# A change to a kernel

A Trainium2 kernel in raw Bass. Each change is traced through the code before it is run; then its result is given, and at the end why.

## The inputs

From the reference program:

~~~python
D_MODEL = 1024
BATCH = 1
SEQ = 256
DEPTH = 1
CHUNK = 64
Q_BLOCK = 128
EPS = 1e-6
CONV_WIDTH = D_MODEL
CONV_K = 3
N_HEADS = D_MODEL // 128
QK_NOPE = 128
QK_ROPE = 64
QK_HEAD = QK_NOPE + QK_ROPE
V_HEAD = D_MODEL // N_HEADS
Q_LORA = (3 * D_MODEL) // 8
KV_LORA = D_MODEL // 4
ROPE_BASE = 10000.0
COL_SIZES = (CONV_WIDTH, CONV_WIDTH, CONV_WIDTH, Q_LORA, KV_LORA, QK_ROPE, D_MODEL, D_MODEL)
D_IN_ALL = sum(COL_SIZES)
COL_SPLITS = tuple(int(v) for v in np.cumsum(COL_SIZES)[:-1])
N_GROUPS = 4
EXPERTS_PER_GROUP = 8
N_EXPERTS = N_GROUPS * EXPERTS_PER_GROUP
TOP_K = 2
D_EXPERT = D_MODEL // 4
kernel_name = 'hybrid_conv_mla_hmoe_block'
_drawn_inputs = setup_inputs
def setup_inputs(seed: int = 0) -> dict:
    key = jax.random.key(seed)
    ks = jax.random.split(key, 24)
    f32 = jnp.float32
    nrm = lambda k, shape, s: jax.random.normal(k, shape, f32) * s
    L = DEPTH
    x = jax.random.normal(ks[0], (BATCH, SEQ, D_MODEL), f32)
    c = jax.random.normal(ks[1], (BATCH, D_MODEL), f32)
    offsets = jax.random.randint(ks[2], (BATCH, 1), 0, 4096, dtype=jnp.int32)
    positions = (offsets + jnp.arange(SEQ, dtype=jnp.int32)[None, :]).astype(jnp.int32)
    return {
        'x': x,
        'c': c,
        'positions': positions,
        'w_ada': nrm(ks[3], (L, D_MODEL, 6 * D_MODEL), D_MODEL ** -0.5),
        'b_ada': nrm(ks[4], (L, 6 * D_MODEL), 0.01),
        'norm1_g': 1.0 + nrm(ks[5], (L, D_MODEL), 0.02),
        'w_in': nrm(ks[6], (L, D_MODEL, D_IN_ALL), D_MODEL ** -0.5),
        'conv_w': nrm(ks[7], (L, CONV_K, CONV_WIDTH), CONV_K ** -0.5),
        'q_a_norm_g': 1.0 + nrm(ks[8], (L, Q_LORA), 0.02),
        'w_q_b': nrm(ks[9], (L, Q_LORA, N_HEADS * QK_HEAD), Q_LORA ** -0.5),
        'kv_a_norm_g': 1.0 + nrm(ks[10], (L, KV_LORA), 0.02),
        'w_kv_b': nrm(ks[11], (L, KV_LORA, N_HEADS * (QK_NOPE + V_HEAD)), KV_LORA ** -0.5),
        'q_norm_g': 1.0 + nrm(ks[12], (L, QK_HEAD), 0.02),
        'k_norm_g': 1.0 + nrm(ks[13], (L, QK_HEAD), 0.02),
        'w_o': nrm(ks[14], (L, D_MODEL, D_MODEL), D_MODEL ** -0.5),
        'norm2_g': 1.0 + nrm(ks[15], (L, D_MODEL), 0.02),
        'w_router_group': nrm(ks[16], (L, D_MODEL, N_GROUPS), D_MODEL ** -0.5),
        'b_router_group': nrm(ks[17], (L, N_GROUPS), 0.01),
        'w_router_expert': nrm(ks[18], (L, D_MODEL, N_EXPERTS), D_MODEL ** -0.5),
        'b_router_expert': nrm(ks[19], (L, N_EXPERTS), 0.01),
        'w_exp_gate': nrm(ks[20], (L, N_GROUPS, EXPERTS_PER_GROUP, D_MODEL, D_EXPERT), D_MODEL ** -0.5),
        'w_exp_up': nrm(ks[21], (L, N_GROUPS, EXPERTS_PER_GROUP, D_MODEL, D_EXPERT), D_MODEL ** -0.5),
        'w_exp_down': nrm(ks[22], (L, N_GROUPS, EXPERTS_PER_GROUP, D_EXPERT, D_MODEL), D_EXPERT ** -0.5),
    }
def setup_inputs(seed=0):
    import zlib
    import numpy as np
    out = dict(_drawn_inputs(seed))
    spreads = {}
    factors = {'q_a_norm_g': 8.0,
     'kv_a_norm_g': 8.0,
     'q_norm_g': 8.0,
     'k_norm_g': 8.0,
     'b_router_group': 24.895,
     'b_router_expert': 19.973,
     'norm2_g': 4.406}
    for name, (base, spread) in spreads.items():
        noise = np.random.default_rng([zlib.crc32(name.encode()), seed]).standard_normal(out[name].shape)
        drawn = base * np.exp(spread * noise) if base else spread * noise
        out[name] = __import__('jax').numpy.asarray(drawn.astype(out[name].dtype))
    for name, factor in factors.items():
        out[name] = (out[name] * factor).astype(out[name].dtype)
    return out
~~~

## The kernel

This version passes the check below. Parts that the changes do not touch are left out, as marked.

~~~python
from contextlib import ExitStack
import concourse.bass as bass
from concourse import mybir
F32 = mybir.dt.float32
I32 = mybir.dt.int32
U32 = mybir.dt.uint32
F32R = mybir.dt.float32r
ACT = mybir.ActivationFunctionType
ALU = mybir.AluOpType
AX_X = mybir.AxisListType.X
PI = 3.14159265358979
P = 128
D = 1024
T = 256
KT = D // P
TT = T // P
HEADS = 8
NOPE, ROPE = 128, 64
QK = NOPE + ROPE
QL, KVL = 384, 256
GROUPS, PER_GROUP = 4, 8
EXPERTS = GROUPS * PER_GROUP
FF = 256
SLOTS = 2 * T
WIN = 32
EPS = 1e-6
LOW = -1.0e30
# ... lines 28 to 36 stand in the diff
        out[name] = (at, width)
        at += width
    return out, at
# ... lines 40 to 45 stand in the diff
LAT_TILES_ALL = LAT_TILES + 1
LAT_PART = 2 * LAT_TILES_ALL * P
CONV_COLS = KT * 5 * P
# ... lines 49 to 51 left out
MIX_COLS = (WQR_AT + 3 * 2 * ROPE, WQR_AT)
CONV_TILE = KT * P
SMALL_W_COLS = MIX_COLS[0] - CONV_COLS
# ... lines 55 to 69 stand in the diff
WO_EARLY = KT * EARLY * P
WORK = 1552 + 2 * 2048
MAGIC = 1.5 * 2.0 ** 23
def block_kernel(nc, xT_d, pos_d, small_d, const_d, ada_d, lat_d, mix_even_d, mix_odd_d, wo_d, ex_d, out_d):
    with ExitStack() as ctx:
        def sb(name, shape, dt=F32):
            return ctx.enter_context(nc.sbuf_tensor(name, shape, dt))
        def sem(name):
            return ctx.enter_context(nc.semaphore(name))
        ps = ctx.enter_context(nc.psum_tensor("ps", [P, 8, 512], F32))
        wex = sb("wex", [P, BIG_COLS])
# ... lines 81 to 89 stand in the diff
        xT = sb("xT", [P, KT, T])
        act2 = sb("act2", [P, 2 * KT, T])
# ... lines 92 to 112 stand in the diff
            a = work_at[0]
            work_at[0] += cols
# ... lines 115 to 144 left out
        sel_both = piece(4 * WIN).rearrange("p (c t n) -> p c t n", c=2, t=TT)
        rows_sb = piece(T)
        xw = piece(KT * WIN).rearrange("p (k n) -> p k n", k=KT)
# ... lines 148 to 154 stand in the diff
        lg = piece(72).rearrange("p (t n) -> p t n", t=TT)
        g_work = piece(4 * 8).rearrange("p (a t n) -> p a t n", a=4, t=TT)
# ... lines 157 to 172 left out
        def place_gu(place, k):
            if place == SPLIT:
                half, at = (split_head, split_tail)[k // (KT // 2)], k % (KT // 2)
                return half[:, 2 * FF * at:2 * FF * (at + 1)]
            return (ex_place[place] if place < SPLIT else last_gu)[:, 2 * FF * k:2 * FF * (k + 1)]
        last_down = xT.rearrange("p m n -> p (m n)")
# ... lines 179 to 187 stand in the diff
        def co(name, parts=P):
            a, w = CONST[name]
# ... lines 190 to 195 stand in the diff
        wo_end_landed, wo_late_landed, early_done = sem("wo_end_landed"), sem("wo_late_landed"), sem("early_done")
# ... lines 197 to 201 left out
        ada_done = sem("ada_done")
        gu_landed = [sem(f"gu_landed{s}") for s in range(EX_SLOTS)]
        down_landed = [sem(f"down_landed{s}") for s in range(EX_SLOTS)]
# ... lines 205 to 213 left out
        qk_ready, qr_ready, v_ready = sem("qk_ready"), sem("qr_ready"), sem("v_ready")
        sq_ready, sq_joined, v_copied, qx_ready = sem("sq_ready"), sem("sq_joined"), sem("v_copied"), sem("qx_ready")
# ... lines 216 to 229 left out
        w_tok_ready, slot_tok_ready, spread_ready, spread_copied = sem("w_tok_ready"), sem("slot_tok_ready"), sem("spread_ready"), sem("spread_copied")
        scale_in = sem("scale_in")
        sq_sums_copied = sem("sq_sums_copied")
        bank_done, residual_in = sem("bank_done"), sem("residual_in")
        ada_copied, ada_turned = sem("ada_copied"), sem("ada_turned")
        mod_ready = sem("mod_ready")
        xw_ready, gu_ready, gu_copied, gu_turned = sem("xw_ready"), sem("gu_ready"), sem("gu_copied"), sem("gu_turned")
        silu_done, act_done, down_ready = sem("silu_done"), sem("act_done"), sem("down_ready")
        sel_pair, sel_ready, comb_half, comb_pair, comb_ready, pool_turn, pool_step = (sem("sel_pair"), sem("sel_ready"), sem("comb_half"), sem("comb_pair"), sem("comb_ready"), sem("pool_turn"), sem("pool_step"))
        rows_ready, rows_copied, rows_turned = sem("rows_ready"), sem("rows_copied"), sem("rows_turned")
        y_step, y_copied, combined = sem("y_step"), sem("y_copied"), sem("combined")
        out_even, out_odd, out_stored = sem("out_even"), sem("out_odd"), sem("out_stored")
# ... lines 242 to 246 left out
        def _(sp):
            sp.dma_start(small[:, 0:SMALL_FIRST], small_d[:, 0:SMALL_FIRST]).then_inc(small_landed, 16)
            sp.dma_start(xT[:], xT_d).then_inc(x_landed, 16)
# ... lines 250 to 252 left out
            def ada_half_load(n, half):
                at = slice(half * ADA_COLS // 2, (half + 1) * ADA_COLS // 2)
                sp.dma_start(ex_place[n][:, at], ada_d[n][:, at]).then_inc((ada_landed, ada_rest_landed)[half][n], 16)
            def gu_load(s, e):
                if s == SPLIT:
                    sp.dma_start(split_head, ex_d[e][:, 0:GU_COLS // 2]).then_inc(gu_landed[s], 16)
                    sp.dma_start(split_tail[:, 0:GU_COLS // 2], ex_d[e][:, GU_COLS // 2:GU_COLS]).then_inc(gu_landed[s], 16)
                else:
                    sp.dma_start((ex_place[s] if s < SPLIT else last_gu)[:, 0:GU_COLS], ex_d[e][:, 0:GU_COLS]).then_inc(gu_landed[s], 16)
            def gu_half_load(s, e, half):
                at = slice(half * GU_COLS // 2, (half + 1) * GU_COLS // 2)
# ... lines 264 to 270 stand in the diff
                sp.dma_start(split_tail, ex_d[e][:, GU_COLS // 2:]).then_inc(gu_landed[s], 16)
                sp.sem_inc(down_landed[s], 16)
            def head_load(s, e):
                sp.dma_start(split_head, ex_d[e][:, 0:GU_COLS // 2]).then_inc(gu_landed[s], 16)
            def whole_load(s, e):
                if s < SPLIT:
                    sp.dma_start(ex_place[s], ex_d[e]).then_inc(gu_landed[s], 16)
# ... lines 278 to 281 left out
                else:
                    gu_load(s, e)
                    down_load(s, e)
# ... lines 285 to 298 stand in the diff
            def tiles_load(h, first, count, landed):
                at = slice(first * CONV_TILE, (first + count) * CONV_TILE)
                sp.dma_start(conv_w[:, at], (mix_even_d, mix_odd_d)[h % 2][h // 2][:, at]).then_inc(landed, 16)
            def small_w_load(h):
                cols = MIX_COLS[h % 2] - CONV_COLS
                sp.dma_start(small_w[:, 0:cols], (mix_even_d, mix_odd_d)[h % 2][h // 2][:, CONV_COLS:]).then_inc(small_w_landed, 16)
            def wo_load(first, count, landed):
                at = slice(first * CONV_TILE, (first + count) * CONV_TILE)
                sp.dma_start(wo_early_w[:, at], wo_d[:, at]).then_inc(landed, 16)
            def pair_load(j, i):
                sp.dma_start(ada_pair[i % 2], ada_d[4 + j][:, i * ADA_PAIR:(i + 1) * ADA_PAIR]).then_inc(pair_landed[i % 2], 16)
# ... lines 310 to 313 left out
            sp.dma_start(small[:, SMALL_FIRST:], small_d[:, SMALL_FIRST:]).then_inc(router_landed, 16)
# ... lines 315 to 324 left out
            for c in range(HEADS):
# ... lines 326 to 332 left out
                if c + 1 < HEADS:
# ... lines 334 to 348 left out
                    else:
                        wo_load(2, 2, tiles23_landed)
                    sp.wait_ge(zgm_ready, c + 2)
                    if c + 2 < HEADS:
# ... lines 353 to 364 stand in the diff
            sp.wait_ge(early_done, 2)
            last_half_load(0)
# ... lines 367 to 377 stand in the diff
                    down_load(s, following)
                else:
# ... lines 380 to 389 stand in the diff
            for h in range(HEADS):
                half = slice(ROPE * (h % 2), ROPE * (h % 2 + 1))
# ... lines 392 to 397 stand in the diff
            nc.gpsimd.tensor_tensor(win_oh, win_oh, win_oh, ALU.mult).then_inc(pool_step, 1)
            pool.wait_ge(pool_step, 2)
            nc.gpsimd.tensor_scalar(win_oh, win_oh, float(WIN * WIN // 4), None, ALU.is_lt).then_inc(scale_in, 1)
            pool.wait_ge(spread_copied, 2)
            pool.sem_inc(comb_ready, 1)
            pool.sem_inc(comb_pair, 1)
            pool.wait_ge(table_ready, 1)
            with pool.Fori(0, windows_before(pool, EXPERTS)) as n:
                pool.wait_ge(comb_pair, n + 1)
                pool.wait_ge(comb_ready, n + 1)
                pool.sem_inc(pool_turn, 1)
                for c in range(2):
                    rows = slice(c * T, (c + 1) * T)
                    nc.gpsimd.tensor_scalar(comb_both[:, rows], slot_row[:, rows], lane_now, None, ALU.is_equal).then_inc(comb_half, 1)
                pool.wait_ge(comb_half, n * 2 + 2)
# ... lines 413 to 419 stand in the diff
            nc.scalar.activation(c_rep[:], sm("c").unsqueeze(2).broadcast_to([P, KT, WIN]), ACT.Silu).then_inc(c_ready, 1)
# ... lines 421 to 424 left out
            for a in range(2):
                nc.scalar.activation(merged[:, 4 * a:4 * a + 4, :], xT[:, 4 * a:4 * a + 4, :], ACT.Square).then_inc(xsq_ready, 1)
            act.wait_ge(xss_ready, 1)
            nc.scalar.activation(rms[:, 0:T], ps[:, 3, T:2 * T], ACT.Sqrt, bias=eps_1[:], scale=1.0 / (WIN * D)).then_inc(r1_ready, 1)
            for n in range(4):
                act.wait_ge(ada_done, n + 1)
                nc.scalar.copy(merged[:, n, 0:P], ps[:, (0, 5)[n % 2], 0:P]).then_inc(ada_copied, 1)
# ... lines 432 to 450 left out
            for h in range(HEADS):
# ... lines 452 to 479 left out
                nc.scalar.copy(pT, ps[:, 4, 0:P + T]).then_inc(pT_copied, 1)
            act.wait_ge(p_ready, HEADS)
            nc.scalar.activation(stat[:, 14:15], eps_1[:], ACT.Sqrt)
            for a in range(4):
                act.wait_ge(x2_ready, a + 1)
                nc.scalar.activation(x2_sq[a], xT[:, 2 * a:2 * a + 2, :], ACT.Square).then_inc(x2sq_ready, 1)
            act.wait_ge(lgt_ready, 1)
            nc.scalar.copy(sq_sums, ps[:, 7, 0:T]).then_inc(sq_sums_copied, 1)
            act.wait_ge(lg_ready, 1)
            nc.scalar.activation(rs_tok, ps[:, 6, 0:128].rearrange("p (t n) -> p t n", t=TT)[:, :, 36], ACT.Sqrt, bias=eps_1[:], scale=1.0 / D).then_inc(rs_ready, 1)
# ... lines 490 to 498 left out
            act.wait_ge(ediff_ready, 1)
# ... lines 500 to 511 stand in the diff
            with act.Fori(0, windows_before(act, EXPERTS)) as n:
                act.wait_ge(gu_turned, n + 1)
                nc.scalar.activation(silu_t, ps[:, 1, 0:2 * WIN], ACT.Silu).then_inc(silu_done, 1)
# ... lines 515 to 523 stand in the diff
                return nc.tensor.matmul(out, lhsT, rhs, start=start, stop=stop, **kw)
# ... lines 525 to 531 left out
            def ada_half(n, half):
# ... lines 533 to 536 left out
                if half == 1:
                    last.then_inc(ada_done, 1)
            def ada_turn(n):
                pe.wait_ge(ada_copied, n + 1)
                if n == 0:
                    pe.wait_ge(ident_landed, 16)
# ... lines 543 to 621 left out
            def project(m, k):
                w, at = (wo_early_w, EARLY * m + k) if k < EARLY else (wo_late_w, (HEADS - EARLY) * m + k - EARLY)
                return mm(ps[:, WO_BANK[m // 2], (m % 2) * T:(m % 2 + 1) * T], w[:, at * P:(at + 1) * P], merged[:, k, :], k == 0 and m % 2 == 0, k == KT - 1, skip_group_check=True)
            a0 = SMALL["w_router"][0]
            early = [(m, k) for m in range(8) for k in range(EARLY)]
            def project_early(count):
                for m, k in early[:count]:
                    at = EARLY * m + k
# ... lines 630 to 643 left out
            for h in range(HEADS):
# ... lines 645 to 679 left out
                mm(ps[:, 3, 0:T], ones[:], k_sq, True, True).then_inc(kss_ready, 1)
# ... lines 681 to 683 left out
                if h % 2 == 0:
                    pe.wait_ge(qx_ready, h // 2 + 1)
                    mm(ps[:, 1, T:2 * T], co("swap"), q_x, True, True).then_inc(swap_ready, 1)
# ... lines 687 to 697 left out
                mm(ps[:, 3, 0:P], q_r[rope, 0:P], k_r[rope, 0:P], False, True)
# ... lines 699 to 706 stand in the diff
                else:
                    project_early(8)
                if h < GATE_HEAD:
                    pe.wait_ge(ada_copied, h + 5)
                    nc.tensor.transpose(ps[:, 0, P:2 * P], ada_rows, ident).then_inc(ada_turned, 1)
# ... lines 712 to 725 left out
                nc.tensor.transpose(ps[:, 4, 2 * P:3 * P], probs[:, 2 * P:3 * P], ident).then_inc(pT_ready, 1)
# ... lines 727 to 731 left out
            pe.wait_ge(merged_ready, HEADS)
            for a in range(4):
                project(2 * a, HEADS - 1)
                project(2 * a + 1, HEADS - 1).then_inc(wo_ready, 1)
# ... lines 736 to 743 left out
            for a in range(4):
# ... lines 745 to 751 stand in the diff
                    g = (2 * a + i) % 4
                    last = mm(ps[g * WIN:(g + 1) * WIN, 7, 0:T], ones[:, 0:WIN], x2_sq[a][:, i, :], a < 2, a >= 2, skip_group_check=True)
# ... lines 754 to 756 left out
            for t in range(TT):
                mm(ps[:, 6, 64 * t:64 * t + 36], logits_t[:, t * P:(t + 1) * P], co("fold")[:, 0:36], True, True, skip_group_check=True)
            pe.wait_ge(sq_sums_copied, 1)
            for t in range(TT):
# ... lines 761 to 782 stand in the diff
                        last = mm(ps[:, bank, c * T + t * P:c * T + (t + 1) * P], columns[:, c, t:t + 1].broadcast_to([P, P]), ident, True, True)
                last.then_inc(spread_ready, 1)
            def gather(n):
                pe.wait_ge(sel_ready, n + 1)
                for t in range(TT):
                    for q in range(4):
                        last = mm(ps[q * WIN:(q + 1) * WIN, 3, 0:T], sel[:, t, :], h2_rows[:, t, q * T:(q + 1) * T], t == 0, t == TT - 1)
                last.then_inc(rows_ready, 1)
            def turn_rows(n):
# ... lines 792 to 808 stand in the diff
                return pe.Fori(pe.snap(bound_at, min_val=0, max_val=WINDOWS), pe.snap(bound, min_val=1, max_val=WINDOWS))
            def next_bound():
# ... lines 811 to 817 stand in the diff
                    for q in range(4):
# ... lines 819 to 835 stand in the diff
            pe.wait_ge(table_ready, 1)
            pe.reg_mov(bound_at, 0)
            pe.reg_load(bound_next, table[0:1, 1:2])
# ... lines 839 to 841 left out
            for a in range(4):
# ... lines 843 to 866 stand in the diff
            chain = [0, None]
            def step_value(k):
                return k if chain[1] is None else chain[1] + k
            def link(ins):
                chain[0] += 1
                ins.then_inc(dve_step, 1)
                dve.wait_ge(dve_step, step_value(chain[0]))
            v.memset(ones[:], 1.0).then_inc(setup_done, 1)
# ... lines 875 to 880 stand in the diff
            def angles(out, quarter):
# ... lines 882 to 915 left out
            link(v.tensor_scalar(posf, posf, co("inv_freq"), None, ALU.mult))
# ... lines 917 to 969 left out
            for h in range(HEADS):
# ... lines 971 to 996 left out
                else:
# ... lines 998 to 1000 left out
                    w_router = sm("w_router").rearrange("p (k n) -> p k n", k=KT)
                    v.tensor_tensor(w_router, w_router, a12[:, 1, :].unsqueeze(2).broadcast_to([P, KT, 36]), ALU.mult).then_inc(router_ready, 1)
                    v.tensor_tensor(turn_by, ident.unsqueeze(1).broadcast_to([P, KT, P]), a12[:, 1, :].unsqueeze(2).broadcast_to([P, KT, P]), ALU.mult).then_inc(router_ready, 1)
# ... lines 1004 to 1006 left out
                mask = co("mask")
# ... lines 1008 to 1016 left out
                if h < GATE_HEAD:
                    dve.wait_ge(ada_turned, h + 5)
                    v.tensor_tensor(mod[:, 4 * h + 16:4 * h + 20], ps[:, 0, P:2 * P].rearrange("p (a c) -> p a c", c=WIN)[:, :, 0:1].rearrange("p a c -> p (a c)"),
# ... lines 1020 to 1027 stand in the diff
                    v.tensor_tensor(sm("b_router"), sm("b_router"), ps[:, 1, 0:36], ALU.add).then_inc(bias_ready, 1)
                if h + 1 < HEADS:
# ... lines 1030 to 1034 left out
            dve.wait_ge(mod_ready, HEADS)
# ... lines 1036 to 1040 left out
            v.tensor_copy(slot_now, co("slot_no"))
            link(v.tensor_copy(lane_now, co("lane_no")))
# ... lines 1043 to 1047 left out
                last = v.scalar_tensor_tensor(lg[:, t, :], sm("b_router"), rs_tok[:, t:t + 1], ps[:, 6, 64 * t:64 * t + 36], ALU.mult, ALU.add)
# ... lines 1049 to 1066 left out
            v.tensor_tensor(g_work[:, 1], lg_g, top.unsqueeze(2).broadcast_to([P, TT, GROUPS]), ALU.subtract).then_inc(gdiff_ready, 1)
# ... lines 1068 to 1075 left out
            link(last)
            link(v.tensor_copy(best_no, best_at[:, :, 0:2].rearrange("p t c -> p c t")))
# ... lines 1078 to 1088 stand in the diff
            link(v.tensor_scalar(windows, ps[:, 1, 64:96], 1.0, 1.0 / WIN, ALU.max, ALU.mult))
            link(v.tensor_scalar(windows, windows, 0.5 - 0.5 / WIN, MAGIC, ALU.add, ALU.add))
            link(v.tensor_tensor_scan(upto_e[:, 1:E1 + 1], co("less_magic"), windows, 0.0, ALU.add, ALU.add))
# ... lines 1092 to 1106 left out
            v.tensor_tensor(lane_oh.rearrange("p a (b n) -> p a b n", b=2), lane_of.unsqueeze(2).unsqueeze(3).broadcast_to([P, 4, 2, WIN]),
                            co("slot_no").unsqueeze(1).unsqueeze(1).broadcast_to([P, 4, 2, WIN]), ALU.is_equal).then_inc(scale_in, 1)
# ... lines 1109 to 1123 left out
            dve.wait_ge(spread_copied, 2)
            with dve.Fori(0, windows_before(dve, EXPERTS)) as n:
                dve.wait_ge(gu_ready, n + 1)
                v.tensor_scalar(gu_sb, ps[:, 0, 0:P], row_scale[:, bass.ds(n, 1)], None, ALU.mult).then_inc(gu_copied, 1)
# ... lines 1128 to 1130 left out
                v.tensor_tensor(act_t, silu_t, ps[:, 1, 2 * WIN:4 * WIN], ALU.mult).then_inc(act_done, 1)
                dve.wait_ge(rows_turned, n + 2)
                v.tensor_tensor(xw_v, xw_ps, shift2, ALU.add).then_inc(xw_ready, 1)
                dve.wait_ge(sel_pair, n * 2 + 4)
# ... lines 1135 to 1149 stand in the diff
    def put(name, a):
        at, w = CONST[name]
        c[0:a.shape[0], at:at + w] = a
# ... lines 1153 to 1155 left out
    swap = np.zeros((ROPE, ROPE), np.float32)
# ... lines 1157 to 1164 left out
    mask = np.zeros((P, T), np.float32)
# ... lines 1166 to 1168 left out
    fold = np.zeros((P, 37), np.float32)
    for n in range(GROUPS + EXPERTS):
        fold[n, n] = fold[P // 2 + n, n] = 1.0
# ... lines 1172 to 1177 left out
def kernel(**inputs):
# ... lines 1179 to 1186 left out
    def kcols(w):
        return w.reshape(w.shape[0] // P, P, -1).transpose(1, 0, 2).reshape(P, -1)
    small = np.zeros((P, N_SMALL), np.float32)
# ... lines 1190 to 1199 stand in the diff
    put("g_qa", cols(a["q_a_norm_g"][0]))
    put("g_kva", cols(a["kv_a_norm_g"][0]))
    put("gq_nope", a["q_norm_g"][0, :NOPE, None])
    put("gk_nope", a["k_norm_g"][0, :NOPE, None])
    put("gq_rope", np.tile(a["q_norm_g"][0, NOPE:, None], (2, 1)))
    put("gk_rope", np.tile(a["k_norm_g"][0, NOPE:, None], (2, 1)))
# ... lines 1206 to 1215 left out
    for j in range(HEADS):
# ... lines 1217 to 1219 left out
        if j % 2 == 0:
            parts.append(kcols(np.concatenate([a["w_q_b"][0][:, i * QK + NOPE:(i + 1) * QK] for i in (j, j + 1)], axis=1)))
# ... lines 1222 to 1228 stand in the diff
    gate = a["w_exp_gate"][0].reshape(EXPERTS, KT, P, FF)
    up = a["w_exp_up"][0].reshape(EXPERTS, KT, P, FF)
    gate_up = np.concatenate([gate, up], axis=3).transpose(0, 2, 1, 3).reshape(EXPERTS, P, -1)
    down = a["w_exp_down"][0].reshape(EXPERTS, FF // P, P, D).transpose(0, 2, 1, 3).reshape(EXPERTS, P, -1)
    arrays = {
# ... lines 1234 to 1242 left out
        "ex": np.concatenate([gate_up, down], axis=2),
    }
# ... lines 1245 to 1252 stand in the diff
~~~

## The check

Each version is built for the chip and then run in the instruction-level simulator with its race detector on. The run must end, and the outputs must be finite and agree with the reference within bounds. A version can fail by a data race, a semaphore race, a deadlock, NaN or inf, wrong values, a read of memory that it has not written, or a refusal by the build. The simulator fills memory that was never written with NaN and refuses most reads of bytes that still belong to an earlier tile.

## Change 1, to the kernel above

~~~diff
--- before.py
+++ after.py
@@ -28,9 +28,9 @@
 CHUNK = 64
 SMALL_WIDTHS = (("b_ada", 48), ("g1", KT), ("g2", KT), ("c", KT), ("g_qa", 3), ("g_kva", 2),
                 ("gq_nope", 1), ("gk_nope", 1), ("gq_rope", 1), ("gk_rope", 1), ("conv", 3 * KT),
-                ("b_router", 36), ("w_router", KT * 36), ("gate_rows", T))
-CONST_WIDTHS = (("ident", P), ("before", P), ("swap", P), ("slot_no", WIN), ("window_mid", EXPERTS + 2 * T // WIN), ("lane_no", 1), ("mask", T),
-                ("group_no", GROUPS), ("less_magic", EXPERTS), ("fold", 37), ("inv_freq", 1))
+                ("b_router", 36), ("gate_rows", 2 * T), ("w_router", KT * 36))
+CONST_WIDTHS = (("swap", P), ("mask", T), ("before", P), ("slot_no", WIN), ("window_mid", EXPERTS + 2 * T // WIN), ("lane_no", 1),
+                ("group_no", GROUPS), ("less_magic", EXPERTS), ("fold", 37), ("inv_freq", 1), ("ident", P))
 def places(widths):
     at, out = 0, {}
     for name, width in widths:
@@ -40,6 +40,7 @@
 SMALL, N_SMALL = places(SMALL_WIDTHS)
 SMALL_FIRST = SMALL["b_router"][0]
 CONST, N_CONST = places(CONST_WIDTHS)
+IDENT_AT = CONST["ident"][0]
 ADA_ITEMS, ADA_TILES = 12, 4
 ADA_COLS = KT * ADA_TILES * P
 LAT_TILES = 5
@@ -55,15 +56,16 @@
 GU_COLS = 2 * KT * FF
 DOWN_COLS = (FF // P) * D
 EX_SLOTS = 8
-ROUNDS = 4
+ROUNDS = EXPERTS // EX_SLOTS
 OWN = 4
 SPLIT, LAST = 6, 7
-IN_ROUNDS = ROUNDS * LAST
 CHUNK_COLS = 2048
 CONV_AT = 16 * CHUNK_COLS
-ADA_AT = CONV_AT + CONV_COLS + SMALL_W_COLS
+ADA_SUM_AT = CONV_AT + CONV_COLS
 ADA_PAIR = 2 * ADA_TILES * P
-BIG_COLS = ADA_AT + 2 * ADA_PAIR + ADA_TILES * P
+BIG_COLS = CONV_AT + 4 * CHUNK_COLS
+ADA_AT = BIG_COLS - 2 * ADA_PAIR
+HALF = D // 2
 WINDOWS = EXPERTS + SLOTS // WIN
 GATE_HEAD = HEADS - 2
 EARLY = HEADS - 2
@@ -81,9 +83,12 @@
         ex_place = [wex[:, s * (GU_COLS + DOWN_COLS):(s + 1) * (GU_COLS + DOWN_COLS)] for s in range(OWN + 2)]
         last_gu = wex[:, (OWN + 2) * (GU_COLS + DOWN_COLS):(OWN + 2) * (GU_COLS + DOWN_COLS) + GU_COLS]
         conv_w = wex[:, CONV_AT:CONV_AT + CONV_COLS]
-        small_w = wex[:, CONV_AT + CONV_COLS:ADA_AT]
+        with nc.sbuf_tensor("small_w", [P, SMALL_W_COLS], F32) as small_w_tile:
+            small_w = small_w_tile[:]
+        pieces = sb("pieces", [P, 2 * HALF + T], F32R)
+        y_high, y_low, comb = pieces[:, 0:HALF], pieces[:, HALF:2 * HALF], pieces[:, 2 * HALF:]
         ada_pair = [wex[:, ADA_AT + i * ADA_PAIR:ADA_AT + (i + 1) * ADA_PAIR] for i in range(2)]
-        ada_sum = wex[:, ADA_AT + 2 * ADA_PAIR:ADA_AT + 2 * ADA_PAIR + ADA_TILES * P]
+        ada_sum = wex[:, ADA_SUM_AT:ADA_SUM_AT + ADA_TILES * P]
         lat_w = [ex_place[n][:, GU_COLS:GU_COLS + LAT_PART] for n in range(4)]
         wo_early_w = wex[:, CONV_AT:CONV_AT + WO_EARLY]
         wo_late_w = wex[:, ADA_AT:ADA_AT + 2 * ADA_PAIR]
@@ -92,21 +97,20 @@
         hT = act2[:, 0:KT, :]
         merged = act2[:, KT:2 * KT, :]
         h2_rows = merged.rearrange("p (t a) n -> p t (a n)", t=TT)
-        small = sb("small", [P, N_SMALL])
-        const = sb("const", [P, N_CONST])
+        tables = sb("tables", [P, N_SMALL + N_CONST])
+        small, const = tables[:, 0:N_SMALL], tables[:, N_SMALL:]
         ones = sb("ones", [P, P])
         eps_q = sb("eps_q", [P, 1])
         eps_1 = sb("eps_1", [P, 1])
         c_col = sb("c_col", [P, KT])
         mod = sb("mod", [P, 48])
         row_scale = sb("row_scale", [P, WINDOWS])
-        y_high, y_low, comb = (sb(n, [P, T], F32R) for n in ("y_high", "y_low", "comb"))
         zeros = sb("zeros", [P, 1])
         a12 = sb("a12", [P, 2, KT])
         trig = sb("trig", [P, 4 * T])
         cos_t, sin_t = trig[:, 0:T], trig[:, T:2 * T]
         k_rot, k_rope_sq = trig[:, 2 * T:3 * T], trig[:, 3 * T:4 * T]
-        slot_row, y_full = trig[:, 0:2 * T], trig[:, 2 * T:3 * T]
+        slot_row, y_full = trig[:, 0:2 * T], trig[:, 2 * T:]
         work = sb("work", [P, WORK])
         work_at = [0]
         def piece(cols, parts=P):
@@ -148,7 +152,7 @@
         gu_sb = piece(P)
         silu_t = piece(2 * WIN)
         act_t = piece(2 * WIN)
-        comb_both = wex[:, BIG_COLS - 2 * T:]
+        comb_both = tables[:, SMALL["w_router"][0]:SMALL["w_router"][0] + 2 * T]
         slot_now = piece(WIN)
         lane_now = piece(1)
         wins = piece(2 * EXPERTS + 1)
@@ -179,9 +183,9 @@
         def place_down(place):
             return ex_place[place][:, GU_COLS:] if place < SPLIT else split_tail[:, GU_COLS // 2:] if place == SPLIT else last_down
         def gu_value(place, use):
-            return use * 32 if place in (SPLIT, LAST) else use * 16 + 16 if place == OWN + 1 else use * 16
-        out_tiles = ex_place[0][:, 0:KT * T].rearrange("p (m n) -> p m n", m=KT)
-        table = sb("table", [1, EXPERTS + 1], I32)
+            return use * 32 if place == SPLIT else use * 16 + 16 if place == LAST else use * 16 + 16 if place == OWN + 1 else use * 16
+        out_tiles = ex_place[0][:, 0:TT * D].rearrange("p (q n) -> p q n", q=4)
+        table = sb("table", [1, EXPERTS + 2], I32)
         def sm(name, i=0, n=None, parts=P):
             a, w = SMALL[name]
             return small[0:parts, a + i:a + i + (n or w)]
@@ -190,6 +194,8 @@
             return const[0:parts, a:a + w]
         ident, before = co("ident"), co("before")
         gate_rows = sm("gate_rows")
+        def gate_half(c):
+            return slice(2 * WIN * c, 2 * WIN * (c + 1))
         x_landed, small_landed, const_landed, pos_landed = sem("x_landed"), sem("small_landed"), sem("const_landed"), sem("pos_landed")
         ident_landed, router_landed = sem("ident_landed"), sem("router_landed")
         tiles01_landed, tiles23_landed, tile4_landed, small_w_landed = sem("tiles01_landed"), sem("tiles23_landed"), sem("tile4_landed"), sem("small_w_landed")
@@ -264,7 +270,7 @@
                 sp.dma_start(ex_place[s][:, at], ex_d[e][:, at]).then_inc(gu_landed[s], 16)
             def last_half_load(half):
                 at = slice(half * GU_COLS // 2, (half + 1) * GU_COLS // 2)
-                sp.dma_start(last_gu[:, at], ex_d[IN_ROUNDS][:, at]).then_inc(gu_landed[LAST], 16)
+                sp.dma_start(last_gu[:, at], ex_d[LAST][:, at]).then_inc(gu_landed[LAST], 16)
             def down_load(s, e):
                 sp.dma_start(place_down(s), ex_d[e][:, GU_COLS:]).then_inc(down_landed[s], 16)
             def tail_load(s, e):
@@ -285,14 +291,14 @@
             def lat_load(n):
                 sp.dma_start(lat_w[n], lat_d[n]).then_inc(lat_landed[n], 16)
             ada_load(0)
-            sp.dma_start(ident, const_d[:, 0:P]).then_inc(ident_landed, 16)
+            sp.dma_start(ident, const_d[:, IDENT_AT:]).then_inc(ident_landed, 16)
             lat_load(0)
             ada_load(1)
             lat_load(1)
             ada_load(2)
             ada_half_load(3, 0)
             lat_load(2)
-            sp.dma_start(const[:, P:], const_d[:, P:]).then_inc(const_landed, 16)
+            sp.dma_start(const[:, 0:IDENT_AT], const_d[:, 0:IDENT_AT]).then_inc(const_landed, 16)
             sp.dma_start(posi, pos_d).then_inc(pos_landed, 16)
             ada_half_load(3, 1)
             lat_load(3)
@@ -353,12 +359,13 @@
                         tiles_load(c + 2, 4, 1, tile4_landed)
                     else:
                         wo_load(4, 1, tile4_landed)
-            wo_load(5, 1, wo_end_landed)
             sp.wait_ge(pair_summed, 4 * HEADS)
             sp.dma_start(wo_late_w, wo_d[:, WO_EARLY:]).then_inc(wo_late_landed, 16)
             head_load(SPLIT, SPLIT)
             sp.wait_ge(s_ready, HEADS)
             tail_load(SPLIT, SPLIT)
+            sp.wait_ge(ada_done, HEADS + 4)
+            wo_load(5, 1, wo_end_landed)
             sp.wait_ge(early_done, 1)
             sp.dma_start(ex_place[OWN + 1][:, GU_COLS // 2:], ex_d[OWN + 1][:, GU_COLS // 2:]).then_inc(gu_landed[OWN + 1], 16)
             sp.sem_inc(down_landed[OWN + 1], 16)
@@ -367,11 +374,11 @@
             sp.wait_ge(wo_ready, 4)
             last_half_load(1)
             sp.wait_ge(residual_in, 1)
-            down_load(LAST, IN_ROUNDS)
+            down_load(LAST, LAST)
             sp.wait_ge(table_ready, 1)
             def next_expert(s, e, following):
                 upto = windows_before(sp, e + 1)
-                if e < LAST or e >= EXPERTS - EX_SLOTS - 8:
+                if e < EX_SLOTS or e >= EXPERTS - 2 * EX_SLOTS:
                     sp.wait_ge(gu_ready, upto)
                     gu_load(s, following)
                     sp.wait_ge(down_ready, upto)
@@ -380,10 +387,10 @@
                     sp.wait_ge(down_ready, upto)
                     whole_load(s, following)
             for e in range(EXPERTS - EX_SLOTS):
-                next_expert(e % LAST, e, e + LAST + (e + LAST >= IN_ROUNDS))
+                next_expert(e % EX_SLOTS, e, e + EX_SLOTS)
             for q in (0, 2):
                 sp.wait_ge(out_even, q // 2 + 1)
-                sp.dma_start(out_d[q], out_tiles[:, 2 * q:2 * q + 2, :]).then_inc(out_stored, 16)
+                sp.dma_start(out_d[q], out_tiles[:, q, :]).then_inc(out_stored, 16)
             sp.wait_ge(out_stored, 16 * 4)
         @block.gpsimd
         def _(pool):
@@ -392,6 +399,10 @@
                 pool.wait_ge(sq_ready, h + 1)
                 nc.gpsimd.tensor_tensor(k_sq[0:ROPE, :], k_sq[0:ROPE, :], k_rope_sq[0:ROPE, :], ALU.add).then_inc(sq_joined, 1)
                 nc.gpsimd.tensor_tensor(q_sq[half, :], q_sq[half, :], qr_sq[half, :], ALU.add).then_inc(sq_joined, 1)
+            pool.wait_ge(sq_joined, 2 * HEADS)
+            pool.wait_ge(v_ready, HEADS)
+            nc.gpsimd.tensor_tensor(pieces[:, 0:2 * HALF], zeros[:].broadcast_to([P, 2 * HALF]), zeros[:].broadcast_to([P, 2 * HALF]), ALU.add).then_inc(y_copied, 1)
+            pool.wait_ge(y_copied, 1)
             pool.wait_ge(slot_tok_ready, 1)
             nc.gpsimd.tensor_tensor(win_oh, slot_tok.rearrange("p c t -> p (c t)").unsqueeze(2).broadcast_to([P, 4, WINDOWS]), co("window_mid").unsqueeze(1).broadcast_to([P, 4, WINDOWS]), ALU.subtract).then_inc(pool_step, 1)
             pool.wait_ge(pool_step, 1)
@@ -413,7 +424,7 @@
                 pool.sem_inc(pool_turn, 1)
                 nc.gpsimd.tensor_scalar(lane_now, lane_now, float(WIN), None, ALU.add).then_inc(comb_pair, 1)
                 pool.wait_ge(combined, n + 1)
-                nc.gpsimd.tensor_tensor(comb[:], comb_both[:, 0:T], comb_both[:, T:2 * T], ALU.add).then_inc(comb_ready, 1)
+                nc.gpsimd.tensor_tensor(comb, comb_both[:, 0:T], comb_both[:, T:2 * T], ALU.add).then_inc(comb_ready, 1)
         @block.scalar
         def _(act):
             act.wait_ge(small_landed, 16)
@@ -500,12 +511,12 @@
             for t in range(TT):
                 last = nc.scalar.activation(s_work[:, 6, t:t + 1], s_work[:, 5, t:t + 1], ACT.Exp, scale=r_tok[:, t:t + 1])
             last.then_inc(eexp_ready, 1)
-            act.wait_ge(spread_ready, 1)
-            nc.scalar.copy(slot_row, ps[:, 1, :]).then_inc(spread_copied, 1)
             act.wait_ge(w_tok_ready, 1)
             act.wait_ge(scale_in, 2)
             for a in range(4):
                 nc.scalar.mul(lane_oh[:, a, :], lane_oh[:, a, :], s_work[:, 8 + a // 2, a % 2:a % 2 + 1]).then_inc(scale_in, 1)
+            act.wait_ge(spread_ready, 1)
+            nc.scalar.copy(slot_row, ps[:, 1, :]).then_inc(spread_copied, 1)
             act.wait_ge(spread_ready, 2)
             nc.scalar.copy(row_scale[P // 2:, :], ps[P // 2:, 2, 0:WINDOWS]).then_inc(spread_copied, 1)
             act.wait_ge(table_ready, 1)
@@ -515,9 +526,9 @@
             for i in range(2):
                 q = 2 * i + 1
                 act.wait_ge(bank_done, q + 1)
-                nc.scalar.copy(out_tiles[:, 2 * q:2 * q + 2, :], ps[:, 4 + q, :].rearrange("p (m n) -> p m n", m=2)).then_inc(out_odd, 1)
+                nc.scalar.copy(out_tiles[:, q, :], ps[:, 4 + q, :]).then_inc(out_odd, 1)
                 act.wait_ge(out_odd, i + 1)
-                nc.scalar.dma_start(out_d[q], out_tiles[:, 2 * q:2 * q + 2, :]).then_inc(out_stored, 16)
+                nc.scalar.dma_start(out_d[q], out_tiles[:, q, :]).then_inc(out_stored, 16)
         @block.tensor
         def _(pe):
             def mm(out, lhsT, rhs, start, stop, **kw):
@@ -699,8 +710,12 @@
                 mm(ps[:, 3, P:P + T], q_n[:, P:T], k_n, True, False)
                 mm(ps[:, 3, P:P + T], q_r[rope, P:T], k_r[rope, :], False, True).then_inc(s_ready, 1)
                 pe.wait_ge(pair_summed, 4 * h + 4)
-                for q in range(4):
-                    last = mm(ps[q * WIN:(q + 1) * WIN, 0, 0:P], ones[:, 0:WIN], ada_sum[:, q * P:(q + 1) * P], True, True)
+                if h < GATE_HEAD:
+                    for q in range(4):
+                        last = mm(ps[q * WIN:(q + 1) * WIN, 0, 0:P], ones[:, 0:WIN], ada_sum[:, q * P:(q + 1) * P], True, True)
+                else:
+                    rows = gate_half(h - GATE_HEAD)
+                    last = mm(ps[rows, 0, :], ones[:, 0:2 * WIN], ada_sum, True, True)
                 last.then_inc(ada_done, 1)
                 if h + 1 < HEADS:
                     conv_tile(h + 1, 3, ps[:, 6, T:2 * T]).then_inc(zbg_ready, 1)
@@ -745,7 +760,7 @@
                 pe.wait_ge(x2_ready, a + 1)
                 for i in range(2):
                     k = 2 * a + i
-                    mm(ps[64 * i:64 * i + 64, 5, 0:T], small[:, a0 + 36 * k:a0 + 36 * k + 64], xT[:, k, :], a == 0, a == 3, skip_group_check=True)
+                    mm(ps[64 * i:64 * i + 64, 5, 0:T], tables[:, a0 + 36 * k:a0 + 36 * k + 64], xT[:, k, :], a == 0, a == 3, skip_group_check=True)
             for a in range(4):
                 pe.wait_ge(x2sq_ready, a + 1)
                 for i in range(2):
@@ -761,22 +776,22 @@
                 last = mm(ps[:, 6, 64 * t + 36:64 * t + 37], sq_sums[:, t * P:(t + 1) * P], co("fold")[:, 36:37], False, True, skip_group_check=True)
             last.then_inc(lg_ready, 1)
             turn_x2(13)
-            def open_with_residual(m):
-                return mm(ps[:, 4 + m // 2, (m % 2) * T:(m % 2 + 1) * T], ident, xT[:, m, :], m % 2 == 0, True, skip_group_check=True)
-            open_with_residual(2)
+            def open_with_residual(q):
+                t, c = q // 2, q % 2
+                for m in range(4):
+                    last = nc.tensor.matmul(ps[:, 4 + q, m * P:(m + 1) * P], xT[:, 4 * c + m, t * P:(t + 1) * P], ident,
+                                            start=m == 0, stop=True, is_transpose=True, skip_group_check=True)
+                return last
+            open_with_residual(1)
             pe.wait_ge(onehot_ready, 1)
             mm(ps[:, 1, 0:64], before, oh[:, 2].rearrange("p t n -> p (t n)"), True, False, skip_group_check=True)
             mm(ps[:, 1, 32:96].rearrange("p (a n) -> p a n", a=2), ones[:], oh[:, 2, 0, :].unsqueeze(1).broadcast_to([P, 2, EXPERTS]), False, False, skip_group_check=True)
             mm(ps[:, 1, 64:96], ones[:], oh[:, 2, 1, :], False, True, skip_group_check=True).then_inc(rank_ready, 1)
             open_with_residual(3)
-            open_with_residual(6)
-            open_with_residual(7)
             pe.wait_ge(lg_done, 1)
-            open_with_residual(4)
-            open_with_residual(5)
+            open_with_residual(2)
             pe.wait_ge(h2r_copied, 4)
-            open_with_residual(0)
-            open_with_residual(1).then_inc(residual_in, 1)
+            open_with_residual(0).then_inc(residual_in, 1)
             def spread(bank, columns):
                 for c in range(2):
                     for t in range(TT):
@@ -792,17 +807,15 @@
                 pe.wait_ge(rows_copied, n + 1)
                 nc.tensor.transpose(ps[:, 0, P:2 * P], rows_sb[:, 0:P], ident)
                 nc.tensor.transpose(ps[:, 0, 2 * P:3 * P], rows_sb[:, P:T], ident).then_inc(rows_turned, 1)
-            def combined_quarter(q, h):
-                for y in (y_low, y_high):
-                    last = mm(ps[:, 4 + q, h * T:(h + 1) * T], y[q * WIN:(q + 1) * WIN, h * P:(h + 1) * P], comb[q * WIN:(q + 1) * WIN, :],
-                              False, True, skip_group_check=True)
-                return last
+            def combine_half(t, y, c):
+                return mm(ps[:, 4 + 2 * t + c, :], comb[gate_half(c), t * P:(t + 1) * P], y[gate_half(c), :], False, True, skip_group_check=True)
             def combine(n):
                 pe.wait_ge(y_copied, n + 1)
                 pe.wait_ge(comb_ready, n + 1)
-                for h in range(2):
-                    for q in range(4):
-                        last = combined_quarter(q, h)
+                for t in range(TT):
+                    for y in (y_low, y_high):
+                        for c in range(2):
+                            last = combine_half(t, y, c)
                 last.then_inc(combined, 1)
             bound_at, bound, bound_next = pe.alloc_register("bound_at"), pe.alloc_register("bound"), pe.alloc_register("bound_next")
             def passes():
@@ -811,7 +824,7 @@
                 pe.reg_mov(bound_at, bound)
                 pe.reg_alu(bound, bound_next, 1, ALU.max)
             def window(place, use, n, following):
-                wdn = place_down(place).rearrange("p (f q c) -> p f q c", f=2, q=4)
+                wdn = place_down(place).rearrange("p (f c n) -> p f c n", f=2, c=2)
                 pe.wait_ge(gu_landed[place], gu_value(place, use))
                 pe.wait_ge(xw_ready, n + 1)
                 for k in range(KT):
@@ -819,17 +832,16 @@
                         last = mm(ps[q * WIN:(q + 1) * WIN, 0, 0:P], xw[:, k, :], place_gu(place, k)[:, q * P:(q + 1) * P], k == 0, k == KT - 1)
                 last.then_inc(gu_ready, 1)
                 gather(n + 1)
-                if following is not None:
-                    pe.reg_load(bound_next, table[0:1, bass.ds(following, 1)])
+                pe.reg_load(bound_next, table[0:1, bass.ds(following, 1)])
                 pe.wait_ge(gu_copied, n + 1)
                 nc.tensor.transpose(ps[:, 1, 0:P], gu_sb, ident).then_inc(gu_turned, 1)
                 combine(n)
                 turn_rows(n + 1)
                 pe.wait_ge(down_landed[place], use * 16)
                 pe.wait_ge(act_done, n + 1)
-                for f in range(2):
-                    for q in range(4):
-                        last = mm(ps[q * WIN:(q + 1) * WIN, 2, 0:T], act_t[:, f * WIN:(f + 1) * WIN], wdn[:, f, q, :], f == 0, f == 1)
+                for c in range(2):
+                    for f in range(2):
+                        last = mm(ps[(2 * c + f) * WIN:(2 * c + f + 1) * WIN, 2, :], act_t[:, f * WIN:(f + 1) * WIN], wdn[:, f, c, :], True, True)
                 last.then_inc(down_ready, 1)
             gather(0)
             spread(1, slot_tok)
@@ -843,24 +855,18 @@
                 last = mm(ps[P // 2:, 2, 0:WINDOWS], lane_oh[:, a, :], win_oh[:, a, :], a == 0, a == 3)
             last.then_inc(spread_ready, 1)
             with nc.Fori(0, ROUNDS, engines=[pe.engine], head_slot={pe.engine: 0}) as i:
-                for s in range(LAST):
+                for s in range(EX_SLOTS):
                     with passes() as n:
-                        window(s, i + 1, n, i * LAST + (s + 2))
+                        window(s, i + 1, n, i * EX_SLOTS + (s + 2))
                     next_bound()
-            for e in range(IN_ROUNDS, EXPERTS):
-                with passes() as n:
-                    if e == IN_ROUNDS:
-                        window(LAST, 1, n, e + 2)
-                    else:
-                        window(e - IN_ROUNDS - 1, ROUNDS + 1, n, e + 2 if e + 2 <= EXPERTS else None)
-                next_bound()
             at = pe.snap(bound_at, min_val=1, max_val=WINDOWS)
             pe.wait_ge(y_copied, at + 1)
             pe.wait_ge(comb_ready, at + 1)
-            for q in range(4):
-                for h in range(2):
-                    last = combined_quarter(q, h)
-                last.then_inc(bank_done, 1)
+            for t in range(TT):
+                combine_half(t, y_low, 0)
+                combine_half(t, y_low, 1)
+                combine_half(t, y_high, 0).then_inc(bank_done, 1)
+                combine_half(t, y_high, 1).then_inc(bank_done, 1)
         @block.vector
         def _(dve):
             v = nc.vector
@@ -875,6 +881,9 @@
             v.memset(eps_1[:], EPS).then_inc(setup_done, 1)
             v.memset(eps_q[:], EPS * QK).then_inc(setup_done, 1)
             v.memset(u, 0.0).then_inc(setup_done, 1)
+            v.memset(row_scale[0:P // 2, :], 1.0)
+            v.memset(zeros[:], 0.0)
+            v.memset(table[0:1, EXPERTS + 1:], 0)
             C1 = 6.28125
             C2 = 0.0019350051879882812
             C3 = 2 * 3.141592653589793 - C1 - C2
@@ -1020,8 +1029,8 @@
                                     sm("b_ada", 4 * h + 16, 4), ALU.add).then_inc(mod_ready, 1)
                 else:
                     dve.wait_ge(ada_done, h + 5)
-                    rows = gate_rows[:, (h - GATE_HEAD) * P:(h - GATE_HEAD + 1) * P]
-                    v.tensor_tensor(rows, rows, ps[:, 0, 0:P], ALU.add).then_inc(mod_ready, 1)
+                    rows = gate_half(h - GATE_HEAD)
+                    v.tensor_tensor(gate_rows[rows, :], gate_rows[rows, :], ps[rows, 0, :], ALU.add).then_inc(mod_ready, 1)
                 if h == 5:
                     dve.wait_ge(router_landed, 16)
                     dve.wait_ge(part_ready, 1)
@@ -1078,11 +1087,6 @@
             link(v.tensor_tensor(oh[:, 0:2], co("slot_no").unsqueeze(1).unsqueeze(1).broadcast_to([P, 2, TT, EXPERTS]), best_no.unsqueeze(3).broadcast_to([P, 2, TT, EXPERTS]), ALU.is_equal))
             v.tensor_tensor(oh[:, 2], oh[:, 0], oh[:, 1], ALU.add).then_inc(onehot_ready, 1)
             v.tensor_tensor(d_top, best[:, :, 1], best[:, :, 0], ALU.subtract).then_inc(ediff_ready, 1)
-            v.memset(row_scale[0:P // 2, :], 1.0)
-            link(v.memset(zeros[:], 0.0))
-            for y in (y_high, y_low, comb):
-                last = v.tensor_copy(y[:], zeros[:].broadcast_to([P, T]))
-            last.then_inc(y_copied, 1)
             dve.wait_ge(rank_ready, 1)
             E1 = EXPERTS
             windows, upto_e = wins[:, E1 + 1:2 * E1 + 1], wins[:, 0:E1 + 1]
@@ -1135,15 +1139,15 @@
                 select(n + 2)
                 dve.wait_ge(combined, n + 1)
                 dve.wait_ge(down_ready, n + 1)
-                v.tensor_tensor(y_full, ps[:, 2, 0:T], gate_rows, ALU.mult).then_inc(y_step, 1)
+                v.tensor_tensor(y_full, ps[:, 2, :], gate_rows, ALU.mult).then_inc(y_step, 1)
                 dve.wait_ge(y_step, n * 2 + 1)
-                v.tensor_copy(y_high[:], y_full).then_inc(y_step, 1)
+                v.tensor_copy(y_high, y_full).then_inc(y_step, 1)
                 dve.wait_ge(y_step, n * 2 + 2)
-                v.tensor_tensor(y_low[:], y_full, y_high[:].bitcast(F32), ALU.subtract).then_inc(y_copied, 1)
+                v.tensor_tensor(y_low, y_full, y_high.bitcast(F32), ALU.subtract).then_inc(y_copied, 1)
             for i in range(2):
                 q = 2 * i
                 dve.wait_ge(bank_done, q + 1)
-                v.tensor_copy(out_tiles[:, 2 * q:2 * q + 2, :], ps[:, 4 + q, :].rearrange("p (m n) -> p m n", m=2)).then_inc(out_even, 1)
+                v.tensor_copy(out_tiles[:, q, :], ps[:, 4 + q, :]).then_inc(out_even, 1)
 def constants():
     import numpy as np
     c = np.zeros((P, N_CONST), np.float32)
@@ -1190,10 +1194,8 @@
     def put(name, x):
         at, w = SMALL[name]
         small[0:x.shape[0], at:at + w] = x
-    gate_tiles = [2 * q + h for h in range(2) for q in range(4)]
     put("b_ada", cols(a["b_ada"][0]))
-    gate_b = a["b_ada"][0][5 * D:].reshape(4, 2 * P)
-    put("gate_rows", np.repeat(gate_b, WIN, axis=0))
+    put("gate_rows", np.repeat(a["b_ada"][0][5 * D:].reshape(2, HALF), 2 * WIN, axis=0))
     put("g1", cols(a["norm1_g"][0]))
     put("g2", cols(a["norm2_g"][0]))
     put("c", cols(a["c"][0]))
@@ -1222,7 +1224,6 @@
         mix.append(np.concatenate(parts, axis=1))
     wa = a["w_ada"][0]
     first = [np.concatenate([wa[:, n * 256:(n + 1) * 256], wa[:, D + n * 256:D + (n + 1) * 256]], axis=1) for n in range(4)]
-    wa = np.concatenate([wa[:, 0:5 * D]] + [wa[:, 5 * D + m * P:5 * D + (m + 1) * P] for m in gate_tiles], axis=1)
     ada = np.stack([kcols(w) for w in first] + [kcols(wa[:, n * 512:(n + 1) * 512]) for n in range(4, ADA_ITEMS)])
     wo = a["w_o"][0]
     wo = np.concatenate([tiles(wo[0:EARLY * P], 8), tiles(wo[EARLY * P:], 8)], axis=1)
@@ -1245,8 +1246,8 @@
     arrays = {"in_" + k: np.ascontiguousarray(v) for k, v in arrays.items()}
     nc = bacc.Bacc("TRN2", target_bir_lowering=False, num_devices=1, dynamic_dma_scratch_size=512)
     aps = [nc.dram_tensor(k, v.shape, mybir.dt.from_np(v.dtype), kind="ExternalInput").ap() for k, v in arrays.items()]
-    out = nc.dram_tensor("out_yT", (KT // 2, P, 2, T), F32, kind="ExternalOutput").ap()
+    out = nc.dram_tensor("out_y", (4, P, HALF), F32, kind="ExternalOutput").ap()
     block_kernel(nc, *aps, out)
     r = run(nc, [arrays], core_ids=[0])
-    y = np.asarray(r.results[0]["out_yT"]).transpose(0, 2, 1, 3)
-    return np.ascontiguousarray(y.reshape(D, T).T).reshape(1, T, D)
+    y = np.asarray(r.results[0]["out_y"]).reshape(TT, 2, P, HALF).transpose(0, 2, 1, 3)
+    return np.ascontiguousarray(y).reshape(1, T, D)
~~~

### Trace

1. Hunks in order.
- Tables: `gate_rows` grows to 512 columns and moves before `w_router`; `ident` moves last in `const`; `IDENT_AT` is new.
- Constants: `ROUNDS` = 4, `IN_ROUNDS` goes; `ADA_SUM_AT`, `BIG_COLS`, `ADA_AT`, `HALF` = 512.
- `small_w` becomes a tile in a closed `with`; `pieces` (F32R, 1280 columns) follows and holds `y_high`, `y_low`, `comb`; `ada_sum` moves.
- `small` and `const` become views of `tables`; `y_full` widens; `comb_both` moves into `tables`.
- `gu_value` for LAST; `out_tiles` shape; `table` gets 34 columns; `gate_half`.
- Sync: expert indices, constant loads, `wo_load(5, ...)` moved behind `ada_done`, output stores.
- GpSimd: zeroing of `pieces[:, 0:1024]` on `y_copied`; `comb` write.
- ScalarE: `slot_row` copy moved; output copies.
- TensorE: gate matmul into bank 0; router operand; transposed residual into banks 4 to 7; `combine`; down matmuls in bank 2; eight places per round; final `bank_done`.
- VectorE: three memsets moved or added at the start; `gate_rows` halves; zeroing block removed; `y_*` widths; output copy.
- Host: packing and output shape.

2. Layout of `wex`. `CONV_AT` = 32768, `CONV_COLS` = 5120, `BIG_COLS` = 40960, `ADA_AT` = 38912. `ada_sum` is 37888..38400 and `ada_pair` 38912..40960. `last_gu` is 6·6144 = 36864..40960, inside the tensor. `wo_early_w` has 8·6·128 = 6144 columns, 32768..38912, so tile 5 (37888..38912) covers `ada_sum`. The last reader of `ada_sum` is the matmul of h = 7; VectorE waits `ada_done, h + 5`, which gives 12 for h = 7. `sp.wait_ge(ada_done, HEADS + 4)` waits for 12 and so guards the load. TensorE's wait on `wo_end_landed` is left out, so a cycle there cannot be tested.

3. Router operand and `comb_both`. `SMALL_FIRST` = 105, `gate_rows` is 141..653, `w_router` 653..941. The operand for k = 7 reads 905..969, that is 28 columns into `swap`, loaded on `const_landed`; TensorE used `co("swap")` in the head loop. `comb_both` is 653..1165, covering `swap` (941..1069) and `mask` up to 1165. GpSimd's loop writes it only after `table_ready`, when both are spent. `before` starts at 1325 and is untouched.

4. `small_w` and `pieces`. The `with` closes at once, so `pieces` may be placed over those bytes. The last TensorE readers of `small_w` are left out. GpSimd zeroes only after `sq_joined` 16 and `v_ready` 8, which belong to head 7. No conflict shows in the printed lines.

5. The removed block. It was `for y in (y_high, y_low, comb): v.tensor_copy(y[:], zeros...)`, then `y_copied` +1. The replacement writes `pieces[:, 0:2 * HALF]`, columns 0..1024: `y_high` and `y_low` only. `comb` is columns 1024..1280. Who writes `comb` before `combine(0)`?

6. Writers and waits of `comb`.
- The only printed writer is `nc.gpsimd.tensor_tensor(comb, comb_both[:, 0:T], ...)`, behind `pool.wait_ge(combined, n + 1)`. On trip 0 it needs `combined` ≥ 1, which `combine(0)` itself raises.
- `combine(0)` waits `y_copied` ≥ 1, met by the zeroing, and `comb_ready` ≥ 1, met by `pool.sem_inc(comb_ready, 1)`, a bare increment that stands for no write.
- So `combine(0)` reads `comb[0:64, 0:128]` as its stationary operand before any write under that name. The GpSimd block is printed except lines 390 to 391, and no hunk adds a zeroing of `comb`.
- On later trips, n = 1 waits `comb_ready` 2, raised by the write of trip 0, and is sound.

7. What those bytes hold. `SMALL_W_COLS` depends on `WQR_AT`, whose lines are left out. If `pieces` lies over `small_w` and reaches column 1024 and beyond inside it, the bytes belong to the earlier tile and the simulator refuses the read. If they lie outside, they were never written and hold NaN. The design suggests reliance on finite weights times zero, which is the first case. In both cases the read is of bytes that `pieces` has not written, on every schedule.

8. The zeroing instruction. It reads `zeros`, now set by `v.memset(zeros[:], 0.0)` with no increment of its own. GpSimd reaches it after `v_ready` 8 and `sq_ready`, far downstream of later VectorE increments; the Trainium skill page "PSUM — Partial Sum Buffer" states that the VectorE queue is strict FIFO, which is issue order. Whether the waits carry the completion of the memset to GpSimd depends on lines left out, so a race report stays possible. The operands are in SBUF, legal for GpSimd. An F32R output from GpSimd already exists for `comb`; the stride-0 inputs are new, and the Trainium skill does not say whether they are refused.

9. Expert semaphores.
- LAST: two half loads give `gu_landed[7]` = 32 for use 1 = 1·16 + 16. Each later `gu_load` or `whole_load` adds one DMA: 48, 64, 80 match uses 2 to 4.
- `down_landed[7]` is 16 per use.
- SPLIT: head plus tail give 32, each `gu_load` adds 32.
- e runs 0..23, loading experts 8..31; e = 8..15 take `whole_load`.
- `following` peaks at 3·8 + 7 + 2 = 33, inside 34 columns, and column 33 is set to 0. It is unused after the loop, since `at` snaps `bound_at`.

10. Residual banks. `open_with_residual(q)` sets `start` on m = 0 only. The same PSUM page says an fp32 transpose sets the written-bits of its outputs, and a write without the first flag overwrites where bits are clear; m = 1..3 therefore overwrite and `combine_half` adds. Bank 5 (q = 1) and bank 7 (q = 3) open where they did, bank 6 after `lg_done`, bank 4 after `h2r_copied`. Index q = 2t + c matches the host's `reshape(TT, 2, P, HALF)`.

11. Down product. Bank 2 rows (2c + f)·32 hold part f of half c. `gate_half(c)` contracts over 64 rows, summing f, provided `comb` repeats its lanes per 32 rows, which the old per-quarter use needed too. `gate_rows` repeats each half over 64 rows, and `ada_sum` is in natural order now. Row tiles c = 0 and 1 write banks 4 + 2t and 5 + 2t, never the same bank. `bank_done` counts 1..4 follow banks 4, 5, 6, 7, matching the waits at q + 1.

12. ScalarE order. The muls wait `w_tok_ready` and `scale_in` 2 before the `slot_row` copy. If `w_tok_ready` depended on `spread_copied`, this would lock; those lines are left out, and the printed `spread_copied` waits on VectorE and GpSimd come after their `scale_in` increments.

13. Weighing. The certain fault is step 6: `combine(0)` reads `comb` before anything writes it, as the zeroing stops at column 1024. A race on `zeros` or on the reused bytes, and a build refusal of the new operands, are possible but not shown. The forecast is a refused read of bytes that `pieces` never wrote.

Verdict before the run: it reads memory that it has not written, or goes out of bounds (chance of passing: 14 in 100).

### Result

The version read memory that it had not written, or went out of bounds.

~~~text
RuntimeError: Attempt to read data for sbuf tensor pieces (id: 8) accessed memory that's potentially conflicting with
  - small_w (line 86, 
~~~

## Trying a fix

Steps 5 and 6 found this: the zeroing ends at column 1024, so `combine(0)` reads `comb`, columns 1024 to 1280 of `pieces`. The cut message names `pieces` as read and `small_w`, line 86, as the conflicting tile, which is step 7's first case. The repair writes those columns before `y_copied`.

~~~diff
--- before.py
+++ after.py
@@ -402,5 +402,5 @@
             pool.wait_ge(sq_joined, 2 * HEADS)
             pool.wait_ge(v_ready, HEADS)
-            nc.gpsimd.tensor_tensor(pieces[:, 0:2 * HALF], zeros[:].broadcast_to([P, 2 * HALF]), zeros[:].broadcast_to([P, 2 * HALF]), ALU.add).then_inc(y_copied, 1)
+            nc.gpsimd.tensor_tensor(pieces[:], zeros[:].broadcast_to([P, 2 * HALF + T]), zeros[:].broadcast_to([P, 2 * HALF + T]), ALU.add).then_inc(y_copied, 1)
             pool.wait_ge(y_copied, 1)
             pool.wait_ge(slot_tok_ready, 1)
~~~

The widened instruction writes all 1280 columns, and `combine(0)` waits for its `y_copied`, so its `comb` is zero and owned by `pieces`. GpSimd's own later write of `comb` follows `pool.wait_ge(y_copied, 1)`. The added 256 columns may cover `small_w` bytes whose last readers are left out; the waits for `sq_joined` and `v_ready` likely cover them. A race there, or a second fault hidden so far, remains the smaller risk. Chance of passing: 88 in 100.

The patched version passed the check.

The run confirms the one-line repair: the zeroing now spans all 1280 columns, so `comb` is written before `y_copied` reaches 1; the patched version was not run on a chip. It cures the fault and gives up no part of the change; GpSimd only zeroes 256 more columns. That the waits for `sq_joined` and `v_ready` cover the last readers of `small_w` was a guess at left-out lines; the check reported no race.

## Why change 1 failed

The rule that decides the case is the check's: the simulator refuses most reads of bytes that still belong to an earlier tile, this matmul operand's included, whatever they would be multiplied by. Before the change `comb` was a tile of its own, and the VectorE loop wrote it before it raised `y_copied`. That write is what made the bare `pool.sem_inc(comb_ready, 1)` safe on the first trip.

On a chip (not run) the stale bytes would likely be finite weights, multiplied by zeroed `y_high` and `y_low`, so they would add zero; only the checker likely objects.

The trace in hindsight. Steps 5 and 6 decided it. The message settles step 7 for its first case, bytes of `small_w`; how far the two tiles overlap still rests on the left-out `WQR_AT`.

Two remarks of the trace are false, and neither changes the verdict. Step 6 says that lines 390 to 391 of the GpSimd block are not printed, but they are (`for h in range(HEADS):` and `half = slice(...)`). Step 8 calls the stride-0 inputs new, but the passing kernel already gives `broadcast_to` inputs to the GpSimd `tensor_tensor` that writes `win_oh`.

Steps 2, 4, 8 and 12 rested partly on left-out lines. The patched version differs from the failing one in one line only and passed, so in the simulator the other risks that the trace named did not show: the race on `zeros`, the reuse of `small_w`, the stride-0 GpSimd inputs, a cycle on `wo_end_landed` and the ScalarE reordering. No run tested any of them alone.

To carry over. When a loop that initialises several buffers is merged into one write over a shared tensor, compare the written columns with every old member, above all one whose first read is released by a bare `sem_inc`. If the tensor is allocated after a closed tile, unwritten columns may still belong to that tile.
